# A change to a kernel

A Trainium2 kernel in raw Bass. Each change is traced through the code before it is run; then its result is given, and at the end why.

## The inputs

From the reference program:

~~~python
D_MODEL = 1024
BATCH = 1
SEQ = 2048
DEPTH = 1
N_MIXERS = 2
N_POOL_LAYERS = (DEPTH + N_MIXERS - 1) // N_MIXERS
N_LRU_LAYERS = DEPTH // N_MIXERS
N_META = 16
POOL_WINDOWS = (2, 4, 8, 16)
N_POOL_GROUPS = len(POOL_WINDOWS)
POOL_GROUP = D_MODEL // N_POOL_GROUPS
LRU_WIDTH = D_MODEL
LRU_HEADS = 4
LRU_HEAD_DIM = LRU_WIDTH // LRU_HEADS
LRU_C = 8.0
CONV_WIDTH = 4
CONV_LEFT = 1
N_DIRS = 2
N_EXPERTS = 16
CAPACITY_FACTOR = 2
D_EXPERT = 2048
RMS_EPS = 1e-6
kernel_name = "hybrid_pool_rglru_ec_moe_encoder"
_drawn_inputs = setup_inputs
def setup_inputs(seed: int = 0) -> dict:
    key = jax.random.key(seed)
    ks = jax.random.split(key, 20)
    f32 = jnp.float32
    nrm = lambda k, s: jax.random.normal(k, s, f32)
    R, H, hd = LRU_WIDTH, LRU_HEADS, LRU_HEAD_DIM
    a8 = jax.random.uniform(ks[12], (N_LRU_LAYERS, N_DIRS, R), f32, 0.9, 0.999)
    s = a8 ** (1.0 / LRU_C)
    lam = jnp.log(s) - jnp.log1p(-s)
    return {
        "x": nrm(ks[0], (BATCH, SEQ, D_MODEL)),
        "meta_tokens": nrm(ks[1], (N_META, D_MODEL)),
        "norm_mix": 1.0 + 0.02 * nrm(ks[2], (DEPTH, D_MODEL)),
        "norm_ffn": 1.0 + 0.02 * nrm(ks[3], (DEPTH, D_MODEL)),
        "norm_final": 1.0 + 0.02 * nrm(ks[4], (D_MODEL,)),
        "pool_w": nrm(ks[5], (N_POOL_LAYERS, N_POOL_GROUPS, POOL_GROUP, POOL_GROUP)) * POOL_GROUP ** -0.5,
        "pool_scale": 1.0 + 0.02 * nrm(ks[6], (N_POOL_LAYERS, D_MODEL)),
        "lru_w_in": nrm(ks[7], (N_LRU_LAYERS, D_MODEL, 2 * R)) * D_MODEL ** -0.5,
        "lru_conv_w": nrm(ks[8], (N_LRU_LAYERS, CONV_WIDTH, R)) * CONV_WIDTH ** -0.5,
        "lru_conv_b": 0.01 * nrm(ks[9], (N_LRU_LAYERS, R)),
        "lru_w_gates": nrm(ks[10], (N_LRU_LAYERS, N_DIRS, 2, H, hd, hd)) * hd ** -0.5,
        "lru_b_gates": 0.01 * nrm(ks[11], (N_LRU_LAYERS, N_DIRS, 2, H, hd)),
        "lru_lambda": lam,
        "lru_w_out": nrm(ks[13], (N_LRU_LAYERS, R, D_MODEL)) * R ** -0.5,
        "router_w": nrm(ks[14], (DEPTH, D_MODEL, N_EXPERTS)) * D_MODEL ** -0.5,
        "moe_w_gate": nrm(ks[15], (DEPTH, N_EXPERTS, D_MODEL, D_EXPERT)) * D_MODEL ** -0.5,
        "moe_w_up": nrm(ks[16], (DEPTH, N_EXPERTS, D_MODEL, D_EXPERT)) * D_MODEL ** -0.5,
        "moe_w_down": nrm(ks[17], (DEPTH, N_EXPERTS, D_EXPERT, D_MODEL)) * D_EXPERT ** -0.5,
    }
def setup_inputs(seed=0):
    import zlib
    import numpy as np
    out = dict(_drawn_inputs(seed))
    spreads = {}
    factors = {'meta_tokens': 6.924,
     'norm_mix': 3.501,
     'norm_ffn': 4.969,
     'norm_final': 2.862,
     'pool_scale': 3.45}
    for name, (base, spread) in spreads.items():
        noise = np.random.default_rng([zlib.crc32(name.encode()), seed]).standard_normal(out[name].shape)
        drawn = base * np.exp(spread * noise) if base else spread * noise
        out[name] = __import__('jax').numpy.asarray(drawn.astype(out[name].dtype))
    for name, factor in factors.items():
        out[name] = (out[name] * factor).astype(out[name].dtype)
    return out
~~~

## The kernel

This version passes the check below. Parts that the changes do not touch are left out, as marked.

~~~python
from contextlib import ExitStack
import numpy as np
import concourse.bass as bass
from concourse import mybir
D = 1024
SEQ = 2048
META = 16
T = SEQ + META
NE = 16
CAP = 2 * T // NE
F = 2048
WINDOWS = (2, 4, 8, 16)
G = len(WINDOWS)
GD = D // G
EPS = 1e-6
P = 128
KD = D // P
KF = F // P
HALO = 8
STEP = P - 2 * HALO
NT = -(-(T - 2 * HALO) // STEP)
LAST = T - P
NC24 = 24
NEG_SLOT = -1000.0
SLOT0 = CAP // 2
NBITS = 30
TOK_BLOCKS = ((0, 128), (128, 128), (256, CAP - 256))
def tile_start(c):
    return min(STEP * c, LAST)
def tile_valid(c):
    lo = 0 if c == 0 else (HALO if c < NT - 1 else tile_start(NT - 2) + P - HALO - LAST)
    hi = P if c == NT - 1 else P - HALO
    return lo, hi
def constant_columns():
    cols = {}
    at = 0
    for name, n in (("pool", 3 * G * P), ("ident", P), ("tri", P), ("same_expert", P), ("first", NE),
                    ("slots", CAP), ("reset", NE * NT), ("valid", NT), ("valid_m1", NT),
                    ("tok_hi", NT), ("tok_lo", NT), ("bits", NBITS + 1)):
        cols[name] = (at, at + n)
        at += n
    return cols, at
def constants():
    cols, n = constant_columns()
    a = np.zeros((P, n), np.float32)
    def put(name, v):
        a[:, cols[name][0]:cols[name][1]] = np.asarray(v, np.float32).reshape(P, -1)
    pool = np.zeros((P, 3, G, P), np.float64)
# ... lines 49 to 56 left out
    put("pool", pool)
    put("ident", np.eye(P))
    k = np.arange(P)
    put("tri", k[:, None] < k[None, :])
    put("same_expert", (k[:, None] % NE) == (k[None, :] % NE))
    put("first", k[:, None] == np.arange(NE)[None, :])
    put("slots", np.broadcast_to(np.arange(CAP) - SLOT0, (P, CAP)))
    reset = np.ones((P, NE, NT))
    reset[:, :, 0] = 0
    put("reset", reset)
    valid = np.zeros((P, NT))
# ... lines 68 to 73 left out
    put("valid_m1", valid - 1)
    put("tok_hi", tok // 16)
    put("tok_lo", tok % 16)
    put("bits", np.broadcast_to(np.array([2.0 ** (NBITS - 1 - b) for b in range(NBITS)] + [0.0]),
                                (P, NBITS + 1)))
    return a
def encoder_kernel(nc: bass.Bass, x, meta_tokens, norm_mix, norm_ffn, norm_final, pool_w, pool_scale,
                   router_w, moe_w_gate, moe_w_up, moe_w_down, consts, out):
    f32, f32r = mybir.dt.float32, mybir.dt.float32r
    bf16, i32 = mybir.dt.bfloat16, mybir.dt.int32
    ALU = mybir.AluOpType
    ACT = mybir.ActivationFunctionType
    AX = mybir.AxisListType
    ds = bass.ds
    cols, NCONST = constant_columns()
    POOL_COLS = cols["pool"][1]
    h_acc = nc.dram_tensor("h_acc", [T, D], f32, kind="Internal").ap()
    u_rows = nc.dram_tensor("u_rows", [T, D], f32, kind="Internal").ap()
# ... lines 92 to 96 left out
    with ctx:
        def sb(name, shape, dt, where=ctx):
            return where.enter_context(nc.sbuf_tensor(name, shape, dt))
        def sem(name):
            return ctx.enter_context(nc.semaphore(name))
        raw = sb("raw", [P, 4, 8 * 256], f32)
        w_hi = sb("w_hi", [P, 4, 8, P], f32r)
        w_lo = sb("w_lo", [P, 4, 8, P], f32r)
# ... lines 105 to 107 left out
        slot = sb("slot", [P, NE + 1, 20], f32)
        vals = sb("vals", [P, NE + 1, 20, 5], bf16)
        listed = sb("listed", [P, 3, 5], f32)
        eps = sb("eps", [P, 1], f32)
        carrier = sb("carrier", [P, 2], f32)
        phase12 = ExitStack()
        cst = sb("cst", [P, NCONST], f32, phase12)
# ... lines 115 to 136 left out
        phase2 = ExitStack()
        lg = sb("lg", [P, NT, NE], f32, phase2)
        peak = sb("peak", [P, NT], f32, phase2)
        total = sb("total", [P, NT], f32, phase2)
        aff = sb("aff", [P, NC24, NE], f32, phase2)
        aff_t = sb("aff_t", [P, 3 * P], f32, phase2)
        above = sb("above", [P, 3 * P], f32, phase2)
        count = sb("count", [P, 1], f32, phase2)
        bits_i = sb("bits_i", [P, NBITS + 1], i32, phase2)
        miss = sb("miss", [P, 1], i32, phase2)
        cand = sb("cand", [P, 1], i32, phase2)
        thr_diag = sb("thr_diag", [P, NE], f32, phase2)
        thr = sb("thr", [P, NE], f32, phase2)
        picked = sb("picked", [P, 2, NT, NE], bf16, phase2)
        tile_tot = sb("tile_tot", [P, 2, NE, NT], f32, phase2)
        tile_cum = sb("tile_cum", [P, 2, NE, NT], f32, phase2)
        need = sb("need", [P, NE], f32, phase2)
        rank = sb("rank", [P, 2, NE, NT], f32, phase2)
        chosen = sb("chosen", [P, NE, NT], f32, phase2)
        place = sb("place", [P, NE, NT], f32, phase2)
        rest = sb("rest", [P, NE, NT], f32, phase2)
        phase2.close()
        phase12.close()
        idx = sb("idx", [P, 3], i32)
# ... lines 161 to 165 left out
        picks = sb("picks", [P, 20, CAP], bf16)
# ... lines 167 to 175 left out
        bank = ctx.enter_context(nc.psum_tensor("bank", [P, 8, 512], f32))
        def const(name):
            a, b = cols[name]
            return cst[:, a:b]
        def quarter_view(s, half):
            return raw[:, s, :].rearrange("p (k f) -> p k f", k=8)[:, :, half * P:(half + 1) * P]
        def two_banks(b):
            return bank[:, b:b + 2, :].rearrange("p a b -> p (a b)")
        loaded_pool = sem("loaded_pool")
        loaded_pw = sem("loaded_pw")
        loaded_c = sem("loaded_c")
# ... lines 187 to 194 left out
        setup_p = sem("setup_p")
# ... lines 196 to 211 left out
        route_v = sem("route_v")
        shifted = sem("shifted")
        exped = sem("exped")
        aff_turned = sem("aff_turned")
        aff_t_done = sem("aff_t_done")
        counted = sem("counted")
        summed = sem("summed")
        thr_ready = sem("thr_ready")
        thr_spread = sem("thr_spread")
        picked_done = sem("picked_done")
        prefixed = sem("prefixed")
        split_hi = sem("split_hi")
        split_lo = sem("split_lo")
        picks_done = sem("picks_done")
# ... lines 226 to 246 left out
        fin_loaded = [sem(f"fin_loaded{s}") for s in range(4)]
        fin_stored = [sem(f"fin_stored{s}") for s in range(4)]
        block = ctx.enter_context(nc.Block())
        SMALL = 5
        QE = 48
        NFIN = SEQ // P
        FIRST, TURNS, BODY = 3, 3, 4
        def upto(i0, j, a):
            return i0 + a + 1 + BODY * j
        def turn(i0, j, a, ring):
            return (i0 + a) // ring + 1 + (BODY // ring) * j
        @block.sync
        def _(sp):
            def load_tile(t, s, rows=None):
                src = x2[ds(STEP * t - META, P), :] if rows is None else rows
                sp.dma_start(h_in[:, s, :], src).then_inc(loaded_h[s], 16)
            sp.dma_start(h_in[0:META, 0, :], meta_tokens).then_inc(loaded_h[0], 16)
            sp.dma_start(h_in[META:P, 0, :], x2[0:P - META, :]).then_inc(loaded_h[0], 16)
            sp.dma_start(cst[:, 0:POOL_COLS], consts[:, 0:POOL_COLS]).then_inc(loaded_pool, 16)
            sp.dma_start(pw[:], pool_w[0].rearrange("g (k p) d -> p (g k) d", p=P)).then_inc(loaded_pw, 16)
            sp.dma_start(pscale[:], pool_scale[0].partition_broadcast(P)).then_inc(loaded_pw, 16)
# ... lines 268 to 270 left out
            load_tile(2, 2)
            sp.dma_start(nffn[:], norm_ffn[0].partition_broadcast(P)).then_inc(loaded_c, 16)
            sp.dma_start(rw[:], router_w[0].rearrange("(k p) e -> p k e", p=P)).then_inc(loaded_c, 16)
            sp.dma_start(ident[:], consts[:, cols["ident"][0]:cols["ident"][1]]).then_inc(loaded_c, 16)
            load_tile(3, 3)
            sp.dma_start(cst[:, POOL_COLS:], consts[:, POOL_COLS:]).then_inc(loaded_c, 16)
            sp.dma_start(nfin[:], norm_final.partition_broadcast(P)).then_inc(loaded_c, 16)
            def tile_out(i0, j, load=None):
                if isinstance(j, int):
                    lo, hi = tile_valid(i0)
                    row0 = tile_start(i0)
                else:
                    lo, hi = HALO, P - HALO
                    row0 = STEP * i0 + (BODY * STEP) * j
                s = i0 % 2
                sp.wait_ge(mixed, upto(i0, j, 0))
                sp.dma_start(h_acc[ds(row0 + lo, hi - lo), :], h_mid[lo:hi, s, :]).then_inc(stored_h[s], 16)
                if load is not None:
                    load(i0 + 4 + BODY * j, i0 % 4)
                sp.wait_ge(normed, upto(i0, j, 0))
                sp.dma_start(u_rows[ds(row0 + lo, hi - lo), :], u_out[lo:hi, s, :]).then_inc(stored_u[s], 16)
            def load_last_tile(t, s):
                load_tile(t, s, x2[LAST - META:SEQ, :])
# ... lines 294 to 298 left out
            def load_piece(view, e, c, s, down=False):
                src = view[e, :, :, c * 256:(c + 1) * 256] if not down else view
                sp.dma_start(raw[:, s, :].rearrange("p (k f) -> p k f", k=8), src).then_inc(loaded_w[s], 16)
            for n, view in enumerate((gate_v, up_v, gate_v, up_v)):
                load_piece(view, 0, n // 2, n)
            for i in range(FIRST - 1 + BODY * TURNS, NT):
                tile_out(i, 0, load_last_tile if i + 4 == NT - 1 else None)
            def gate_up_pieces(e, col, at):
                for n, view in enumerate((gate_v, up_v, gate_v, up_v)):
                    sp.wait_ge(split_lo, at + 2 * n)
                    src = view[ds(e, 1), :, :, ds(col + 256 * (n // 2), 256)]
                    sp.dma_start(raw[:, n, :].rearrange("p (k f) -> p k f", k=8),
                                 src.rearrange("o p k f -> (o p) k f"))\
                      .then_inc(loaded_w[n], 16)
            def expert_pieces(n):
                with sp.Fori(1, 4) as b:
                    gate_up_pieces(n, 512 * b, QE * n + 8 * b - 6)
                for m in range(8):
                    sp.wait_ge(split_lo, QE * n + 32 + 2 * m - 6)
                    src = down_v[ds(n, 1), :, (m % 2) * 8:(m % 2) * 8 + 8, (m // 2) * 256:(m // 2) * 256 + 256]
                    sp.dma_start(raw[:, m % 4, :].rearrange("p (k f) -> p k f", k=8),
                                 src.rearrange("o p k f -> (o p) k f"))\
                      .then_inc(loaded_w[m % 4], 16)
# ... lines 322 to 325 left out
            for n, view in enumerate((gate_v, up_v)):
                sp.wait_ge(split_lo, QE * NE - 6 + 2 * n)
                load_piece(view, 0, 0, n)
            sp.wait_ge(scattered, 48 * NE)
            sp.wait_ge(split_lo, QE * NE + 3)
            def load_final(r, s):
                sp.dma_start(raw[:, s, 0:D], h_acc[ds(512 * r + META + P * s, P), :]).then_inc(fin_loaded[s], 16)
            def store_final(r, s):
                sp.wait_ge(fin_scaled, 4 * r + s + 1)
                sp.dma_start(out[0, ds(512 * r + P * s, P), :], raw[:, s, D:2 * D]).then_inc(fin_stored[s], 16)
            for s in range(4):
                load_final(0, s)
# ... lines 338 to 346 left out
        def _(pool):
            nc.gpsimd.memset(carrier[:], 0.0).then_inc(carrier_set, 1)
            pool.wait_ge(carrier_set, 1)
            nc.gpsimd.memset(ones[:], 1.0).then_inc(setup_p, 1)
            nc.gpsimd.memset(ones_b[:], 1.0).then_inc(setup_p, 1)
            nc.gpsimd.memset(slot[:], NEG_SLOT).then_inc(setup_p, 1)
            nc.gpsimd.memset(vals[:], 0.0).then_inc(setup_p, 1)
            nc.gpsimd.memset(listed[:], 0.0).then_inc(setup_p, 1)
            pool.wait_ge(loaded_c, 16 * SMALL)
            nc.gpsimd.tensor_copy(tri_b[:], const("tri")).then_inc(setup_p, 1)
            nc.gpsimd.tensor_copy(iota[:], const("slots")).then_inc(setup_p, 1)
            def carry_wait():
                nc.gpsimd.tensor_tensor(carrier[:, 0:1], carrier[:, 1:2], carrier[:, 1:2], ALU.mult)\
                  .then_inc(carrier_set, 1)
            def gather():
                for b, (_, n) in enumerate(TOK_BLOCKS):
                    pool.indirect_dma_start(x_rows[0:n, b, :], None, u_rows,
                                            bass.IndirectOffsetOnAxis(ap=idx[0:n, b:b + 1], axis=0))\
                        .then_inc(gathered, 16)
            for s in range(2):
                tiles = len(range(s, NT, 2))
                pool.wait_ge(stored_u[s], 16 * tiles)
                pool.wait_ge(stored_h[s], 16 * tiles)
            pool.wait_ge(list_v, 5)
            gather()
            with pool.Fori(0, NE) as n:
                pool.wait_ge(list_v, 5 * n + 10)
                pool.wait_ge(carrier_set, 2 * n + 1)
                pool.wait_ge(x_turned, 8 * n + 8)
                carry_wait()
                gather()
                pool.wait_ge(y_rows_done, 6 * n + 6)
                pool.wait_ge(list_kept, 2 * n + 2)
                pool.wait_ge(carrier_set, 2 * n + 2)
                pool.wait_ge(scattered, 48 * n)
                carry_wait()
                for b, (_, k) in enumerate(TOK_BLOCKS):
# ... lines 384 to 387 left out
        def _(act):
            def root(dst, src, done):
                nc.scalar.activation(dst, src, ACT.Sqrt, bias=eps[:, 0:1], scale=1.0 / D).then_inc(done, 1)
            nc.scalar.preload_act_table(ACT.Sqrt)
            act.wait_ge(setup_v, 1)
            def square_in(i0, j, a):
                s = (i0 + a) % 4
                act.wait_ge(loaded_h[s], 16 * turn(i0, j, a, 4) + (16 if s == 0 else 0))
                if upto(i0, 0, a - 4) > 0:
                    act.wait_ge(rooted1, upto(i0, j, a - 4))
                nc.scalar.activation(squares[:], h_in[:, s, :], ACT.Square,
                                     accum_out=ss1[:, s:s + 1]).then_inc(squared1, 1)
                act.wait_ge(squared1, upto(i0, j, a))
                root(rms1[:, s:s + 1], ss1[:, s:s + 1], rooted1)
            def step(i0, j):
                def here(a):
                    return i0 + a in range(NT) or not isinstance(j, int)
# ... lines 405 to 441 left out
            def split_ahead(n, block, q):
                a = q + 3
                piece = a // 2
                act.wait_ge(loaded_w[piece % 4], 16 * (piece // 4 + 1) + 16 * (6 * n + block))
                act.wait_ge(quarters, QE * n + 8 * block + a - 3)
                nc.scalar.activation(w_hi[:, a % 4], quarter_view(piece % 4, a % 2), ACT.Copy)\
                  .then_inc(split_hi, 1)
            def round_x(k, done):
                act.wait_ge(x_turned, done)
                nc.scalar.activation(x_hi[:, k], bank[:, 4 + k % 4, 0:CAP], ACT.Copy).then_inc(x_hi_done, 1)
# ... lines 452 to 498 left out
        def _(dve):
            nc.vector.memset(eps[:], EPS).then_inc(setup_v, 1)
            def make_band(i0, j, a):
                s = (i0 + a) % 4
                kind = 1 if not isinstance(j, int) else {0: 0, NT - 1: 2}.get(i0 + a, 1)
                dve.wait_ge(rooted1, upto(i0, j, a))
                nc.vector.reciprocal(inv1[:, s:s + 1], rms1[:, s:s + 1]).then_inc(inverted1, 1)
                dve.wait_ge(inverted1, upto(i0, j, a))
                if upto(i0, 0, a - 2) > 0:
                    dve.wait_ge(pooled, upto(i0, j, a - 2))
                nc.vector.tensor_scalar(band[:, s % 2, :], const("pool")[:, kind * G * P:(kind + 1) * G * P],
                                        inv1[:, s:s + 1], None, ALU.mult).then_inc(banded, 1)
            def step(i0, j):
                def here(a):
                    return i0 + a in range(NT) or not isinstance(j, int)
# ... lines 514 to 542 left out
            for k in range(KD):
                g = k // 2
                nc.vector.scalar_tensor_tensor(out=pw[:, k, :], in0=pw[:, k, :], scalar=nmix[:, k:k + 1],
                                               in1=pscale[:, g * GD:(g + 1) * GD], op0=ALU.mult,
                                               op1=ALU.mult).then_inc(weights_scaled, 1)
            for k in range(0, KD, 4):
                dve.wait_ge(weights_hi, k // 4 + 1)
                nc.vector.tensor_tensor(pw_lo[:, k:k + 4], pw[:, k:k + 4], pw_hi[:, k:k + 4].bitcast(f32),
                                        ALU.subtract).then_inc(pw_split, 1)
            for i in range(-1, FIRST):
                if i == 1:
                    dve.wait_ge(loaded_c, 16 * SMALL)
                step(i, 0)
            with dve.Fori(0, TURNS) as j:
# ... lines 557 to 560 left out
            chain = [0]
            def link(ins):
                chain[0] += 1
                ins.then_inc(route_v, 1)
                dve.wait_ge(route_v, chain[0])
            def over_experts(ap):
                return ap.unsqueeze(2).broadcast_to([P, NT, NE])
            def by_expert(ap):
                return ap.rearrange("p c e -> p e c")
            dve.wait_ge(setup_p, 7)
            dve.wait_ge(routed, NT)
            logits = bank[:, 6, 0:NT * NE].rearrange("p (c e) -> p c e", e=NE)
            link(nc.vector.memset(aff[:], -1.0))
            link(nc.vector.tensor_reduce(peak[:], logits, AX.X, ALU.max))
            nc.vector.tensor_tensor(lg[:], logits, over_experts(peak[:]), ALU.subtract).then_inc(shifted, 1)
            link(nc.vector.tensor_copy(bits_i[:], const("bits")))
            link(nc.vector.tensor_copy(cand[:], bits_i[:, 0:1]))
            dve.wait_ge(exped, 1)
            link(nc.vector.tensor_reduce(total[:], lg[:], AX.X, ALU.add))
            link(nc.vector.reciprocal(total[:], total[:]))
            link(nc.vector.tensor_tensor(lg[:], lg[:], over_experts(total[:]), ALU.mult))
            link(nc.vector.tensor_tensor(lg[:], lg[:], over_experts(const("valid")), ALU.mult))
            nc.vector.tensor_tensor(aff[:, 0:NT, :], lg[:], over_experts(const("valid_m1")), ALU.add)\
              .then_inc(aff_turned, 1)
            dve.wait_ge(aff_t_done, 1)
            link(nc.vector.tensor_copy(aff_t[:], bank[:, 7, 0:3 * P]))
            with dve.Fori(0, NBITS) as b:
                dve.wait_ge(route_v, b + chain[0])
                nc.vector.tensor_scalar(above[:], aff_t[:], cand[:, 0:1].bitcast(f32), None, ALU.is_ge,
                                        ALU.add, accum_out=count[:, 0:1]).then_inc(counted, 1)
                dve.wait_ge(summed, b + 1)
                nc.vector.tensor_scalar(miss[:], bank[:, 5, 0:1], CAP - 0.5, const("bits")[:, ds(b, 1)],
                                        ALU.is_lt, ALU.mult).then_inc(thr_ready, 1)
                dve.wait_ge(thr_ready, b + 1)
                nc.vector.scalar_tensor_tensor(out=cand[:], in0=cand[:], scalar=bits_i[:, ds(b + 1, 1)],
                                               in1=miss[:], op0=ALU.bitwise_xor,
                                               op1=ALU.bitwise_xor).then_inc(route_v, 1)
            chain[0] += NBITS
            dve.wait_ge(route_v, chain[0])
            nc.vector.tensor_scalar(thr_diag[:], const("first"), cand[:, 0:1].bitcast(f32), None, ALU.mult)\
              .then_inc(thr_ready, 1)
            dve.wait_ge(thr_spread, 1)
            link(nc.vector.tensor_copy(thr[:], bank[:, 5, 0:NE]))
            thr_b = thr[:].unsqueeze(1).broadcast_to([P, NT, NE])
            nc.vector.tensor_tensor(picked[:, 0], aff[:, 0:NT, :], thr_b, ALU.is_gt).then_inc(picked_done, 1)
            nc.vector.tensor_tensor(picked[:, 1], aff[:, 0:NT, :], thr_b, ALU.is_equal).then_inc(picked_done, 1)
            part_of = [vals[:, 0:NE, 0:NT, 2 + k].rearrange("p e c -> p c e") for k in range(3)]
            link(nc.vector.tensor_copy(part_of[0], aff[:, 0:NT, :]))
            link(nc.vector.tensor_tensor(lg[:], aff[:, 0:NT, :], part_of[0], ALU.subtract))
            link(nc.vector.tensor_copy(part_of[1], lg[:]))
            link(nc.vector.tensor_tensor(lg[:], lg[:], part_of[1], ALU.subtract))
            link(nc.vector.tensor_copy(part_of[2], lg[:]))
            for k, name in enumerate(("tok_hi", "tok_lo")):
                link(nc.vector.tensor_copy(vals[:, 0:NE, 0:NT, k],
                                           const(name).unsqueeze(1).broadcast_to([P, NE, NT])))
            dve.wait_ge(prefixed, 4)
            for k in range(2):
                pre = bank[:, k, 0:NT * NE].rearrange("p (c e) -> p e c", e=NE)
                tot = bank[:, 2 + k, 0:NT * NE].rearrange("p (c e) -> p e c", e=NE)
                link(nc.vector.tensor_copy(tile_tot[:, k], tot))
                link(nc.vector.tensor_tensor_scan(tile_cum[:, k].rearrange("p e c -> p (e c)"), const("reset"),
                                                  tile_tot[:, k].rearrange("p e c -> p (e c)"), 0.0,
                                                  ALU.mult, ALU.add))
                link(nc.vector.tensor_tensor(rank[:, k], tile_cum[:, k], tile_tot[:, k], ALU.subtract))
                link(nc.vector.tensor_tensor(rank[:, k], pre, rank[:, k], ALU.add))
            link(nc.vector.tensor_scalar(need[:], tile_cum[:, 0, :, NT - 1], -1.0, float(CAP), ALU.mult, ALU.add))
            need_b = need[:].unsqueeze(2).broadcast_to([P, NE, NT])
            link(nc.vector.tensor_tensor(chosen[:], rank[:, 1], need_b, ALU.is_lt))
            link(nc.vector.tensor_tensor(chosen[:], chosen[:], by_expert(picked[:, 1]), ALU.mult))
            link(nc.vector.tensor_tensor(chosen[:], chosen[:], by_expert(picked[:, 0]), ALU.add))
            link(nc.vector.tensor_tensor(place[:], rank[:, 1], need_b, ALU.min))
            link(nc.vector.tensor_tensor(place[:], place[:], rank[:, 0], ALU.add))
            link(nc.vector.scalar_tensor_tensor(out=place[:], in0=place[:], scalar=-NEG_SLOT - SLOT0,
                                                in1=chosen[:], op0=ALU.add, op1=ALU.mult))
            link(nc.vector.tensor_scalar(slot[:, 0:NE, 0:NT], place[:], NEG_SLOT, None, ALU.add))
            def pick(e, c0):
                for c in range(5):
                    src = slot[:, ds(e, 1), ds(c0 + c, 1)].rearrange("p a b -> p (a b)")
                    nc.vector.tensor_scalar(picks[:, ds(c0 + c, 1), :], iota[:].unsqueeze(1), src, None,
                                            ALU.is_equal).then_inc(picks_done, 1)
            def read_list(m):
                dve.wait_ge(listed_ps, m + 1)
                nc.vector.tensor_copy(listed[:, 0:2], bank[:, 6, 0:10].rearrange("p (b v) -> p b v", v=5))\
                  .then_inc(list_v, 1)
                nc.vector.tensor_copy(listed[0:2, 2], bank[0:2, 6, 10:15]).then_inc(list_v, 1)
                dve.wait_ge(list_v, 5 * m + 2)
                nc.vector.tensor_tensor(part[:], listed[:, :, 4], listed[:, :, 3], ALU.add).then_inc(list_v, 1)
                dve.wait_ge(gathered, 48 * m)
                nc.vector.scalar_tensor_tensor(out=idx[:], in0=listed[:, :, 0], scalar=16.0,
                                               in1=listed[:, :, 1], op0=ALU.mult, op1=ALU.add)\
                  .then_inc(list_v, 1)
                dve.wait_ge(list_v, 5 * m + 4)
                nc.vector.tensor_tensor(gates[:], part[:], listed[:, :, 2], ALU.add).then_inc(list_v, 1)
            def split_rest(q, a):
                dve.wait_ge(split_hi, q + 1)
                nc.vector.tensor_tensor(w_lo[:, a % 4], quarter_view(a // 2 % 4, a % 2),
                                        w_hi[:, a % 4].bitcast(f32), ALU.subtract).then_inc(split_lo, 1)
            def rest_of_x(k, count_):
                dve.wait_ge(x_hi_done, count_)
                nc.vector.tensor_tensor(x_lo[:, k], bank[:, 4 + k % 4, 0:CAP], x_hi[:, k].bitcast(f32),
                                        ALU.subtract).then_inc(x_lo_done, 1)
            for a in range(3):
                split_rest(a, a)
            for c0 in (0, 5, 10, 15):
                pick(0, c0)
            read_list(0)
            for k in range(KD):
                rest_of_x(k, k + 1)
            with dve.Fori(0, NE) as n:
                with dve.Fori(0, 4) as b:
                    for q in range(8):
                        fc = 2 * (q // 4) + q % 2
                        if q % 4 >= 2:
                            dve.wait_ge(quarters, QE * n + 8 * b + q + 1)
                            dve.wait_ge(silu_done, KF * n + 4 * b + fc + 1)
                            nc.vector.tensor_tensor(hid[:, fc % 2], silu[:, fc], bank[:, q % 4, 0:CAP],
                                                    ALU.mult).then_inc(hid_done, 1)
                        split_rest(QE * n + 8 * b + q + 3, q + 3)
                        if q % 4 >= 2:
# ... lines 680 to 709 left out
        def _(pe):
            def mm(dst, lhs, rhs, start, stop):
                return nc.tensor.matmul(dst, lhs, rhs, start=start, stop=stop)
            def turn_block(dst, src):
                n = src.shape[0]
                return nc.tensor.matmul(dst, src, ident[0:n, 0:n], is_transpose=True, start=True, stop=True)
            def step(i0, j):
                def here(a):
                    return i0 + a in range(NT) or not isinstance(j, int)
# ... lines 719 to 757 left out
            for i in range(-1, FIRST):
                if i == 2:
                    pe.wait_ge(loaded_c, 16 * SMALL)
                step(i, 0)
            with pe.Fori(0, TURNS) as j:
                for r in range(BODY):
                    step(FIRST + r, j)
            for i in range(FIRST + BODY * TURNS, NT + 3):
                step(i, 0)
            pe.wait_ge(setup_p, 7)
            pe.wait_ge(aff_turned, 1)
            for b in range(3):
                last = turn_block(bank[:, 7, b * P:(b + 1) * P],
                                  aff[:, 8 * b:8 * b + 8, :].rearrange("p c e -> p (c e)"))
            last.then_inc(aff_t_done, 1)
            with pe.Fori(0, NBITS) as b:
                pe.wait_ge(counted, b + 1)
                mm(bank[:, 5, 0:1], const("same_expert"), count[:, 0:1], True, True).then_inc(summed, 1)
            pe.wait_ge(thr_ready, NBITS + 1)
            mm(bank[:, 5, 0:NE], ones[:], thr_diag[:], True, True).then_inc(thr_spread, 1)
            for k in range(2):
                pe.wait_ge(picked_done, k + 1)
                src = picked[:, k].rearrange("p c e -> p (c e)")
                mm(bank[:, k, 0:NT * NE], tri_b[:], src, True, True).then_inc(prefixed, 1)
                mm(bank[:, 2 + k, 0:NT * NE], ones_b[:], src, True, True).then_inc(prefixed, 1)
            def make_list(e, m):
                pe.wait_ge(picks_done, 20 * m + 20)
                pe.wait_ge(y_rows_done, 6 * m if isinstance(m, int) else 6 * m - 6)
                for b, (s0, n) in enumerate(TOK_BLOCKS):
                    for c in range(NT):
                        v = vals[:, ds(e, 1), c, :].rearrange("p a v -> p (a v)")
                        last = mm(bank[0:n, 6, 5 * b:5 * b + 5], picks[:, c, s0:s0 + n], v, c == 0, c == NT - 1)
                last.then_inc(listed_ps, 1)
            def turn_x(k, m):
                if k < 4:
                    if k == 2:
                        pe.wait_ge(list_v, 5 * m + 2)
                else:
                    pe.wait_ge(x_lo_done, 8 * m + k - 3)
                for b, (s0, n) in enumerate(TOK_BLOCKS):
                    last = turn_block(bank[:, 4 + k % 4, s0:s0 + n], x_rows[0:n, b, k * P:(k + 1) * P])
                last.then_inc(x_turned, 1)
            def products(dst, slot4, rhs_hi, rhs_lo, start, stop):
                for k in range(8):
                    mm(dst, w_hi[:, slot4, k], rhs_hi[:, k], start and k == 0, False)
                    mm(dst, w_hi[:, slot4, k], rhs_lo[:, k], False, False)
                    last = mm(dst, w_lo[:, slot4, k], rhs_hi[:, k], False, stop and k == 7)
                return last
            make_list(0, 0)
            pe.wait_ge(gathered, 48)
            for k in range(KD):
                turn_x(k, 0)
            with pe.Fori(0, NE) as n:
                with pe.Fori(0, 4) as b:
                    done = KF * n + 4 * b
                    for q in range(8):
                        fc = 2 * (q // 4) + q % 2
                        pe.wait_ge(split_lo, QE * n + 8 * b + q + 1)
                        dst = bank[:, q % 4, 0:CAP]
                        if q == 0:
# ... lines 818 to 824 left out
                for q in range(16):
                    m = 2 * (q // 4) + q % 2
                    first_half = q % 4 < 2
                    pe.wait_ge(split_lo, QE * n + 32 + q + 1)
                    pe.wait_ge(hid_lo_done, KF * n + (8 if q < 2 else KF))
                    if first_half:
# ... lines 831 to 856 left out
_INS = ["x", "meta_tokens", "norm_mix", "norm_ffn", "norm_final", "pool_w", "pool_scale", "router_w",
        "moe_w_gate", "moe_w_up", "moe_w_down"]
def kernel(**inputs):
# ... lines 860 to 863 left out
    for name in _INS:
        a = np.ascontiguousarray(inputs[name])
        arrays[f"in_{name}"] = a
        args.append(nc.dram_tensor(f"in_{name}", a.shape, mybir.dt.from_np(a.dtype), kind="ExternalInput").ap())
    table = constants()
    arrays["in_consts"] = table
    args.append(nc.dram_tensor("in_consts", table.shape, mybir.dt.float32, kind="ExternalInput").ap())
    args.append(nc.dram_tensor("out_0", (1, SEQ, D), mybir.dt.float32, kind="ExternalOutput").ap())
# ... lines 872 to 875 left out
~~~

## The check

Each version is built for the chip and then run in the instruction-level simulator with its race detector on. The run must end, and the outputs must be finite and agree with the reference within bounds. A version can fail by a data race, a semaphore race, a deadlock, NaN or inf, wrong values, a read of memory that it has not written, or a refusal by the build. The simulator fills memory that was never written with NaN and refuses most reads of bytes that still belong to an earlier tile.

## Change 1, to the kernel above

~~~diff
--- before.py
+++ after.py
@@ -24,6 +24,7 @@
 NEG_SLOT = -1000.0
 SLOT0 = CAP // 2
 NBITS = 30
+PAIRS = NBITS // 2
 TOK_BLOCKS = ((0, 128), (128, 128), (256, CAP - 256))
 def tile_start(c):
     return min(STEP * c, LAST)
@@ -36,7 +37,7 @@
     at = 0
     for name, n in (("pool", 3 * G * P), ("ident", P), ("tri", P), ("same_expert", P), ("first", NE),
                     ("slots", CAP), ("reset", NE * NT), ("valid", NT), ("valid_m1", NT),
-                    ("tok_hi", NT), ("tok_lo", NT), ("bits", NBITS + 1)):
+                    ("tok_hi", NT), ("tok_lo", NT), ("worth", 3 * PAIRS), ("offsets", 4 * (PAIRS + 1))):
         cols[name] = (at, at + n)
         at += n
     return cols, at
@@ -57,7 +58,7 @@
     put("pool", pool)
     put("ident", np.eye(P))
     k = np.arange(P)
-    put("tri", k[:, None] < k[None, :])
+    put("tri", -(k[:, None] >= k[None, :]).astype(np.float32))
     put("same_expert", (k[:, None] % NE) == (k[None, :] % NE))
     put("first", k[:, None] == np.arange(NE)[None, :])
     put("slots", np.broadcast_to(np.arange(CAP) - SLOT0, (P, CAP)))
@@ -74,8 +75,9 @@
     put("valid_m1", valid - 1)
     put("tok_hi", tok // 16)
     put("tok_lo", tok % 16)
-    put("bits", np.broadcast_to(np.array([2.0 ** (NBITS - 1 - b) for b in range(NBITS)] + [0.0]),
-                                (P, NBITS + 1)))
+    low = 4.0 ** np.arange(PAIRS - 1, -1, -1)
+    put("worth", np.broadcast_to(low[:, None] * [1, 3, 1], (P, PAIRS, 3)))
+    put("offsets", np.broadcast_to(np.append(low, 0)[:, None] * [0, 1, 2, 3], (P, PAIRS + 1, 4)))
     return a
 def encoder_kernel(nc: bass.Bass, x, meta_tokens, norm_mix, norm_ffn, norm_final, pool_w, pool_scale,
                    router_w, moe_w_gate, moe_w_up, moe_w_down, consts, out):
@@ -140,21 +142,21 @@
         total = sb("total", [P, NT], f32, phase2)
         aff = sb("aff", [P, NC24, NE], f32, phase2)
         aff_t = sb("aff_t", [P, 3 * P], f32, phase2)
-        above = sb("above", [P, 3 * P], f32, phase2)
-        count = sb("count", [P, 1], f32, phase2)
-        bits_i = sb("bits_i", [P, NBITS + 1], i32, phase2)
-        miss = sb("miss", [P, 1], i32, phase2)
-        cand = sb("cand", [P, 1], i32, phase2)
+        above = sb("above", [P, 3, 3 * P], f32, phase2)
+        count = sb("count", [P, 3], f32, phase2)
+        offsets = sb("offsets", [P, 4 * (PAIRS + 1)], i32, phase2)
+        flips = sb("flips", [P, 3], i32, phase2)
+        base = sb("base", [P, 1], i32, phase2)
+        cand = sb("cand", [P, 4], i32, phase2)
         thr_diag = sb("thr_diag", [P, NE], f32, phase2)
         thr = sb("thr", [P, NE], f32, phase2)
-        picked = sb("picked", [P, 2, NT, NE], bf16, phase2)
-        tile_tot = sb("tile_tot", [P, 2, NE, NT], f32, phase2)
+        picked = sb("picked", [P, 2, NE, NT], bf16, phase2)
         tile_cum = sb("tile_cum", [P, 2, NE, NT], f32, phase2)
         need = sb("need", [P, NE], f32, phase2)
         rank = sb("rank", [P, 2, NE, NT], f32, phase2)
         chosen = sb("chosen", [P, NE, NT], f32, phase2)
         place = sb("place", [P, NE, NT], f32, phase2)
-        rest = sb("rest", [P, NE, NT], f32, phase2)
+        rest = sb("rest", [P, NT, NE], f32, phase2)
         phase2.close()
         phase12.close()
         idx = sb("idx", [P, 3], i32)
@@ -219,6 +221,7 @@
         thr_ready = sem("thr_ready")
         thr_spread = sem("thr_spread")
         picked_done = sem("picked_done")
+        vals_done = sem("vals_done")
         prefixed = sem("prefixed")
         split_hi = sem("split_hi")
         split_lo = sem("split_lo")
@@ -355,6 +358,10 @@
             pool.wait_ge(loaded_c, 16 * SMALL)
             nc.gpsimd.tensor_copy(tri_b[:], const("tri")).then_inc(setup_p, 1)
             nc.gpsimd.tensor_copy(iota[:], const("slots")).then_inc(setup_p, 1)
+            pool.wait_ge(setup_p, 7)
+            for k, name in enumerate(("tok_hi", "tok_lo")):
+                nc.gpsimd.tensor_copy(vals[:, 0:NE, 0:NT, k],
+                                      const(name).unsqueeze(1).broadcast_to([P, NE, NT])).then_inc(vals_done, 1)
             def carry_wait():
                 nc.gpsimd.tensor_tensor(carrier[:, 0:1], carrier[:, 1:2], carrier[:, 1:2], ALU.mult)\
                   .then_inc(carrier_set, 1)
@@ -363,6 +370,20 @@
                     pool.indirect_dma_start(x_rows[0:n, b, :], None, u_rows,
                                             bass.IndirectOffsetOnAxis(ap=idx[0:n, b:b + 1], axis=0))\
                         .then_inc(gathered, 16)
+            for a in range(3):
+                pool.wait_ge(split_hi, a + 1)
+                nc.gpsimd.tensor_tensor(w_lo[:, a], quarter_view(a // 2, a % 2), w_hi[:, a].bitcast(f32),
+                                        ALU.subtract).then_inc(split_lo, 1)
+            pool.wait_ge(aff_turned, 1)
+            src = aff[:, 0:NT, :]
+            for k in range(3):
+                dst = vals[:, 0:NE, 0:NT, 2 + k].rearrange("p e c -> p c e")
+                nc.gpsimd.tensor_copy(dst, src).then_inc(vals_done, 1)
+                if k < 2:
+                    pool.wait_ge(vals_done, 3 + 2 * k)
+                    nc.gpsimd.tensor_tensor(rest[:], src, dst, ALU.subtract).then_inc(vals_done, 1)
+                    pool.wait_ge(vals_done, 4 + 2 * k)
+                    src = rest[:]
             for s in range(2):
                 tiles = len(range(s, NT, 2))
                 pool.wait_ge(stored_u[s], 16 * tiles)
@@ -570,69 +591,72 @@
             dve.wait_ge(setup_p, 7)
             dve.wait_ge(routed, NT)
             logits = bank[:, 6, 0:NT * NE].rearrange("p (c e) -> p c e", e=NE)
-            link(nc.vector.memset(aff[:], -1.0))
             link(nc.vector.tensor_reduce(peak[:], logits, AX.X, ALU.max))
             nc.vector.tensor_tensor(lg[:], logits, over_experts(peak[:]), ALU.subtract).then_inc(shifted, 1)
-            link(nc.vector.tensor_copy(bits_i[:], const("bits")))
-            link(nc.vector.tensor_copy(cand[:], bits_i[:, 0:1]))
+            link(nc.vector.memset(aff[:, NT:NC24, :], -1.0))
+            link(nc.vector.tensor_copy(offsets[:], const("offsets")))
+            link(nc.vector.tensor_copy(cand[:], offsets[:, 0:4]))
             dve.wait_ge(exped, 1)
             link(nc.vector.tensor_reduce(total[:], lg[:], AX.X, ALU.add))
             link(nc.vector.reciprocal(total[:], total[:]))
+            link(nc.vector.tensor_tensor(total[:], total[:], const("valid"), ALU.mult))
             link(nc.vector.tensor_tensor(lg[:], lg[:], over_experts(total[:]), ALU.mult))
-            link(nc.vector.tensor_tensor(lg[:], lg[:], over_experts(const("valid")), ALU.mult))
             nc.vector.tensor_tensor(aff[:, 0:NT, :], lg[:], over_experts(const("valid_m1")), ALU.add)\
               .then_inc(aff_turned, 1)
             dve.wait_ge(aff_t_done, 1)
             link(nc.vector.tensor_copy(aff_t[:], bank[:, 7, 0:3 * P]))
-            with dve.Fori(0, NBITS) as b:
-                dve.wait_ge(route_v, b + chain[0])
-                nc.vector.tensor_scalar(above[:], aff_t[:], cand[:, 0:1].bitcast(f32), None, ALU.is_ge,
-                                        ALU.add, accum_out=count[:, 0:1]).then_inc(counted, 1)
+            with dve.Fori(0, PAIRS) as b:
+                dve.wait_ge(route_v, 2 * b + chain[0])
+                for k in range(3):
+                    nc.vector.tensor_scalar(above[:, k], aff_t[:], cand[:, k + 1:k + 2].bitcast(f32), None,
+                                            ALU.is_ge, ALU.add, accum_out=count[:, k:k + 1]).then_inc(counted, 1)
                 dve.wait_ge(summed, b + 1)
-                nc.vector.tensor_scalar(miss[:], bank[:, 5, 0:1], CAP - 0.5, const("bits")[:, ds(b, 1)],
-                                        ALU.is_lt, ALU.mult).then_inc(thr_ready, 1)
+                nc.vector.scalar_tensor_tensor(out=flips[:], in0=bank[:, 5, 0:3], scalar=CAP - 0.5,
+                                               in1=const("worth")[:, ds(3 * b, 3)], op0=ALU.is_ge,
+                                               op1=ALU.mult).then_inc(thr_ready, 1)
                 dve.wait_ge(thr_ready, b + 1)
-                nc.vector.scalar_tensor_tensor(out=cand[:], in0=cand[:], scalar=bits_i[:, ds(b + 1, 1)],
-                                               in1=miss[:], op0=ALU.bitwise_xor,
+                nc.vector.scalar_tensor_tensor(out=base[:], in0=cand[:, 0:1], scalar=flips[:, 0:1],
+                                               in1=flips[:, 1:2], op0=ALU.bitwise_xor,
                                                op1=ALU.bitwise_xor).then_inc(route_v, 1)
-            chain[0] += NBITS
+                dve.wait_ge(route_v, 2 * b + chain[0] + 1)
+                nc.vector.scalar_tensor_tensor(out=cand[:], in0=offsets[:, ds(4 * b + 4, 4)],
+                                               scalar=base[:, 0:1], in1=flips[:, 2:3].broadcast_to([P, 4]),
+                                               op0=ALU.bitwise_xor, op1=ALU.bitwise_xor).then_inc(route_v, 1)
+            chain[0] += 2 * PAIRS
             dve.wait_ge(route_v, chain[0])
             nc.vector.tensor_scalar(thr_diag[:], const("first"), cand[:, 0:1].bitcast(f32), None, ALU.mult)\
               .then_inc(thr_ready, 1)
             dve.wait_ge(thr_spread, 1)
             link(nc.vector.tensor_copy(thr[:], bank[:, 5, 0:NE]))
-            thr_b = thr[:].unsqueeze(1).broadcast_to([P, NT, NE])
-            nc.vector.tensor_tensor(picked[:, 0], aff[:, 0:NT, :], thr_b, ALU.is_gt).then_inc(picked_done, 1)
-            nc.vector.tensor_tensor(picked[:, 1], aff[:, 0:NT, :], thr_b, ALU.is_equal).then_inc(picked_done, 1)
-            part_of = [vals[:, 0:NE, 0:NT, 2 + k].rearrange("p e c -> p c e") for k in range(3)]
-            link(nc.vector.tensor_copy(part_of[0], aff[:, 0:NT, :]))
-            link(nc.vector.tensor_tensor(lg[:], aff[:, 0:NT, :], part_of[0], ALU.subtract))
-            link(nc.vector.tensor_copy(part_of[1], lg[:]))
-            link(nc.vector.tensor_tensor(lg[:], lg[:], part_of[1], ALU.subtract))
-            link(nc.vector.tensor_copy(part_of[2], lg[:]))
-            for k, name in enumerate(("tok_hi", "tok_lo")):
-                link(nc.vector.tensor_copy(vals[:, 0:NE, 0:NT, k],
-                                           const(name).unsqueeze(1).broadcast_to([P, NE, NT])))
+            thr_b = thr[:].unsqueeze(2).broadcast_to([P, NE, NT])
+            nc.vector.tensor_tensor(picked[:, 0], by_expert(aff[:, 0:NT, :]), thr_b, ALU.is_gt)\
+              .then_inc(picked_done, 1)
+            nc.vector.tensor_tensor(picked[:, 1], by_expert(aff[:, 0:NT, :]), thr_b, ALU.is_equal)\
+              .then_inc(picked_done, 1)
+            def find_slots(e0, e1):
+                n = (e1 - e0) * NT
+                span = slice(e0 * NT, e1 * NT)
+                es = slice(e0, e1)
+                for k in range(2):
+                    link(nc.vector.tensor_tensor_scan(tile_cum[:, k, es].rearrange("p e c -> p (e c)"),
+                                                      const("reset")[:, 0:n], bank[:, 2 + k, span], 0.0,
+                                                      ALU.mult, ALU.add))
+                for k in range(2):
+                    link(nc.vector.tensor_tensor(rank[:, k, es].rearrange("p e c -> p (e c)"), bank[:, k, span],
+                                                 tile_cum[:, k, es].rearrange("p e c -> p (e c)"), ALU.add))
+                link(nc.vector.tensor_scalar(need[:, es], tile_cum[:, 0, es, NT - 1], -1.0, float(CAP),
+                                             ALU.mult, ALU.add))
+                need_b = need[:, es].unsqueeze(2).broadcast_to([P, e1 - e0, NT])
+                link(nc.vector.tensor_tensor(chosen[:, es], rank[:, 1, es], need_b, ALU.is_lt))
+                link(nc.vector.tensor_tensor(chosen[:, es], chosen[:, es], picked[:, 1, es], ALU.mult))
+                link(nc.vector.tensor_tensor(chosen[:, es], chosen[:, es], picked[:, 0, es], ALU.add))
+                link(nc.vector.tensor_tensor(place[:, es], rank[:, 1, es], need_b, ALU.min))
+                link(nc.vector.tensor_tensor(place[:, es], place[:, es], rank[:, 0, es], ALU.add))
+                link(nc.vector.scalar_tensor_tensor(out=place[:, es], in0=place[:, es], scalar=-NEG_SLOT - SLOT0,
+                                                    in1=chosen[:, es], op0=ALU.add, op1=ALU.mult))
+                link(nc.vector.tensor_scalar(slot[:, es, 0:NT], place[:, es], NEG_SLOT, None, ALU.add))
             dve.wait_ge(prefixed, 4)
-            for k in range(2):
-                pre = bank[:, k, 0:NT * NE].rearrange("p (c e) -> p e c", e=NE)
-                tot = bank[:, 2 + k, 0:NT * NE].rearrange("p (c e) -> p e c", e=NE)
-                link(nc.vector.tensor_copy(tile_tot[:, k], tot))
-                link(nc.vector.tensor_tensor_scan(tile_cum[:, k].rearrange("p e c -> p (e c)"), const("reset"),
-                                                  tile_tot[:, k].rearrange("p e c -> p (e c)"), 0.0,
-                                                  ALU.mult, ALU.add))
-                link(nc.vector.tensor_tensor(rank[:, k], tile_cum[:, k], tile_tot[:, k], ALU.subtract))
-                link(nc.vector.tensor_tensor(rank[:, k], pre, rank[:, k], ALU.add))
-            link(nc.vector.tensor_scalar(need[:], tile_cum[:, 0, :, NT - 1], -1.0, float(CAP), ALU.mult, ALU.add))
-            need_b = need[:].unsqueeze(2).broadcast_to([P, NE, NT])
-            link(nc.vector.tensor_tensor(chosen[:], rank[:, 1], need_b, ALU.is_lt))
-            link(nc.vector.tensor_tensor(chosen[:], chosen[:], by_expert(picked[:, 1]), ALU.mult))
-            link(nc.vector.tensor_tensor(chosen[:], chosen[:], by_expert(picked[:, 0]), ALU.add))
-            link(nc.vector.tensor_tensor(place[:], rank[:, 1], need_b, ALU.min))
-            link(nc.vector.tensor_tensor(place[:], place[:], rank[:, 0], ALU.add))
-            link(nc.vector.scalar_tensor_tensor(out=place[:], in0=place[:], scalar=-NEG_SLOT - SLOT0,
-                                                in1=chosen[:], op0=ALU.add, op1=ALU.mult))
-            link(nc.vector.tensor_scalar(slot[:, 0:NE, 0:NT], place[:], NEG_SLOT, None, ALU.add))
+            find_slots(0, 1)
             def pick(e, c0):
                 for c in range(5):
                     src = slot[:, ds(e, 1), ds(c0 + c, 1)].rearrange("p a b -> p (a b)")
@@ -659,11 +683,10 @@
                 dve.wait_ge(x_hi_done, count_)
                 nc.vector.tensor_tensor(x_lo[:, k], bank[:, 4 + k % 4, 0:CAP], x_hi[:, k].bitcast(f32),
                                         ALU.subtract).then_inc(x_lo_done, 1)
-            for a in range(3):
-                split_rest(a, a)
             for c0 in (0, 5, 10, 15):
                 pick(0, c0)
             read_list(0)
+            find_slots(1, NE)
             for k in range(KD):
                 rest_of_x(k, k + 1)
             with dve.Fori(0, NE) as n:
@@ -770,21 +793,22 @@
                 last = turn_block(bank[:, 7, b * P:(b + 1) * P],
                                   aff[:, 8 * b:8 * b + 8, :].rearrange("p c e -> p (c e)"))
             last.then_inc(aff_t_done, 1)
-            with pe.Fori(0, NBITS) as b:
-                pe.wait_ge(counted, b + 1)
-                mm(bank[:, 5, 0:1], const("same_expert"), count[:, 0:1], True, True).then_inc(summed, 1)
-            pe.wait_ge(thr_ready, NBITS + 1)
+            with pe.Fori(0, PAIRS) as b:
+                pe.wait_ge(counted, 3 * b + 3)
+                mm(bank[:, 5, 0:3], const("same_expert"), count[:], True, True).then_inc(summed, 1)
+            pe.wait_ge(thr_ready, PAIRS + 1)
             mm(bank[:, 5, 0:NE], ones[:], thr_diag[:], True, True).then_inc(thr_spread, 1)
             for k in range(2):
                 pe.wait_ge(picked_done, k + 1)
-                src = picked[:, k].rearrange("p c e -> p (c e)")
+                src = picked[:, k].rearrange("p e c -> p (e c)")
                 mm(bank[:, k, 0:NT * NE], tri_b[:], src, True, True).then_inc(prefixed, 1)
                 mm(bank[:, 2 + k, 0:NT * NE], ones_b[:], src, True, True).then_inc(prefixed, 1)
             def make_list(e, m):
-                pe.wait_ge(picks_done, 20 * m + 20)
                 pe.wait_ge(y_rows_done, 6 * m if isinstance(m, int) else 6 * m - 6)
                 for b, (s0, n) in enumerate(TOK_BLOCKS):
                     for c in range(NT):
+                        if b == 0 and c % 5 == 0:
+                            pe.wait_ge(picks_done, 20 * m + c + 5)
                         v = vals[:, ds(e, 1), c, :].rearrange("p a v -> p (a v)")
                         last = mm(bank[0:n, 6, 5 * b:5 * b + 5], picks[:, c, s0:s0 + n], v, c == 0, c == NT - 1)
                 last.then_inc(listed_ps, 1)
@@ -803,6 +827,7 @@
                     mm(dst, w_hi[:, slot4, k], rhs_lo[:, k], False, False)
                     last = mm(dst, w_lo[:, slot4, k], rhs_hi[:, k], False, stop and k == 7)
                 return last
+            pe.wait_ge(vals_done, 7)
             make_list(0, 0)
             pe.wait_ge(gathered, 48)
             for k in range(KD):
~~~

### Trace

1. Hunks in order.
 - `PAIRS = 15`. In `cst`, `bits` becomes `worth` (45 columns) and `offsets` (64). `tri` becomes minus (k >= m).
 - Phase-2 buffers: `above` [P,3,384], `count` [P,3], `offsets`, `flips`, `base`, `cand` [P,4], `picked` [P,2,NE,NT], `rest` [P,NT,NE]. `tile_tot` goes. New semaphore `vals_done`.
 - Pool takes over the token columns of `vals`, the first three `w_lo` splits and the three affinity parts.
 - DVE: radix-4 search, `aff` padding only, `valid` folded into `total`, and `find_slots(0, 1)` before `pick(0, ...)`. `find_slots(1, NE)` comes after `read_list(0)`. The three initial `split_rest` calls go.
 - PE: 15 search matmuls into `bank[:, 5, 0:3]`, expert-major `picked`, `picks_done` waited in fives, and `vals_done` >= 7.

2. Does the radix-4 step find the same threshold? `cand[0]` is the base and `cand[1..3]` are base plus 1, 2, 3 times 4^(14-b). `flips` is (count >= 257.5) times [1,3,1] times the digit. One pass gives 1, two give 1^3 = 2, three give 1^3^1 = 3. At b=0 the offsets are 0 to 3 times 4^14. At b=7 the slice is columns 32 to 35. At b=14 it is columns 60 to 63, all zero, so `cand[:, 0:1]` ends as the base. The largest candidate, 0x3FFFFFFF, is a finite float below 2. The largest worth, 3*4^14, is exact in fp32, so the Vector engine's fp32 arithmetic does not lose it. The digit algebra holds.

3. Semaphores of that loop. `counted` gains 3 per trip; PE waits `3 * b + 3`: 3, 24, 45. `summed` is b+1. `thr_ready` is b+1, with one more for `thr_diag`, and PE waits `PAIRS + 1` = 16. `route_v` gains 2; the waits are `2 * b + chain[0]` and that plus 1. `count` and `cand` are rewritten only after `summed`, `thr_ready` and the `route_v` waits, which cover their readers. `flips` uses one PSUM input and one SBUF input, which is legal.

4. Affinities. For an invalid row `total` becomes 0, so `lg` is 0 and adding `valid_m1` gives -1. The memset fills `aff[:, NT:NC24]`, and the final add fills 0 to NT-1. Every element PE transposes has a writer before `aff_turned`; `link` waits for the memset.

5. Ranks. The matmul with the new `tri_b` gives minus the count from row m on. Adding the inclusive tile sum leaves the exclusive prefix, as before. `const("reset")[:, 0:n]` begins with a zero, for n = 19 and for n = 285. Each scan takes `bank[:, 2 + k, span]` from PSUM and `reset` from SBUF. The arithmetic agrees, if `reset` still holds its values.

6. `vals_done`: the token copies give 2, k=0 copy 3, subtract 4, k=1 copy 5, subtract 6, k=2 copy 7. Waits are 3, 4, 5, 6, then PE's 7. `rest` is written at 4 before it is read. All operands are in SBUF, as GpSimd needs.

7. Can the mixed writers of `split_lo` miscount? Pool gives 1 to 3 before its gather. DVE's first `split_rest` follows `rest_of_x`, which follows `x_hi_done`, `x_turned` and `gathered`. The Trainium skill describes GpSimd's queue as FIFO, but warns that consecutive Pool instructions are no barrier between cores; the intervening Pool `vals_done` waits are on later instructions. ACT's initial splits are left out. No deciding fault is printed here.

8. PE's finer waits: 20m+5, +10, +15, +20 at c = 0, 5, 10, 15. `pick` issues columns 0 to 19 in that order, so each group is written before it is used. `vals` and `slot` are persistent and expert 0's slots are ready.

9. Are PSUM banks 0 to 3 intact for `find_slots(1, NE)`? `make_list` writes bank 6 and `turn_x` writes banks 4 to 7. The expert products that write bank 0 need `x_lo`, which DVE makes after `find_slots(1, NE)`; their q == 0 wait is left out. The prefixes should survive by that path.

10. Is the SBUF that `find_slots(1, NE)` reads still owned? `phase2.close()` and `phase12.close()` precede `idx = sb("idx", [P, 3], i32)`, so `idx`, `picks` and the unseen names around them take the space freed from `cst` on. In the old code every use of `cst` and phase 2 came before `pick(0, ...)` and the first gather. Now fifteen experts are processed after both.

11. Offsets within `cst`, which opens phase12: pool 1536 columns, ident, tri and same_expert to 1920, first to 1936, slots to 2194, reset to 2498. So `reset` is bytes 8776 to 9991 from the start of the freed space. The whole `cst` is 2683 columns, 10732 bytes. `picked` is the other old input still needed; `tile_cum`, `rank`, `chosen` and `place` are live temporaries, in a phase-2 region of about 19 KiB.

12. Which new writes run in that window? `pick(0, ...)` writes `picks`, 20*258*2 = 10320 bytes. Pool passes `pool.wait_ge(list_v, 5)` and issues `gather()` into `x_rows`, at least 3*1024*4 = 12288 bytes. ACT's `round_x` writes `x_hi`, 8*258*4 = 8256 bytes, once `x_turned` rises. `list_v` reaches 5 at the last instruction of `read_list(0)`, just before `find_slots(1, NE)`. Neither the gather nor `round_x` waits on `route_v`, and `find_slots` waits on neither.

13. Exact places of `x_rows` and `x_hi` are left out; `picks` stands after `idx` and five unseen lines. If `x_rows` precedes `picks`, behind small buffers, it covers 8776 to 9991, and the gather overwrites `reset` unordered with the scan. If `picks` itself covers them, the overwrite is ordered by `listed_ps` and the late scan reads overwritten bytes, while a gather over the scratch is still unordered. Only large, later-written buffers filling the first tens of KiB would avoid it. `iota`, `vals` and `slot` are outside; `reset` and `picked` were not moved.

14. A second exposure: Pool still reads `aff` and `rest` for `vals`, while `pick(0, ...)` has no wait on `vals_done`. If `picks` overlies them, that is unordered too.

15. Weighing: counts and arithmetic hold. The certain fact is that phase-2 work now runs after the reuse of its space has begun; the exact overlap rests on unseen lines. The likely first failure is an unordered access between the gather or `round_x` and `find_slots(1, NE)`, with wrong values behind it. The forecast is a data race.

Verdict before the run: it fails with a data race (chance of passing: 35 in 100).

### Result

The version failed with a data race.

~~~text
RaceCondition: Single-core race (core 0)
WRITE(picks) without proper synchronization with prior op READ(cst) which is Pool instruction #13, but this WRITE is only synchronized with Pool instructions through #12.
Prior Instruction I-509 :  PL TensorCopy wait:S[setup_p]>=7 out=[dt.bfloat16@vals_set:[[1700, 128], [100, 16], [5, 19]]] in=[dt.float32@cst_set+2536:[[2683, 128], [0, 16], [1, 19]]]  update:S[vals_done]++1
Current Instruction I-1553 : DVE TensorScalarPtr out=[dt.bfloat16@picks_set+4902:[[5160, 128], [1, 258]]] in=[dt.bfloat16@iota_set:[[258, 128], [1, 258]], dt.float32@slot_set+19:[[340, 128], [1, 1]]] op0=AluOpType.is_equal reverse0=False op1=AluOpType.bypass reverse1=False apply_transpose=False is_tensor_scalar_addr=False is_scalar_tensor_tensor=False is_tensor_tensor_scan=False negate_second_output=False  update:S[picks_done]++1
~~~

## Trying a fix

Step 14 foresaw the missing wait: `picks` column 19 (4902/258) overlays `cst` column 2536, `tok_hi`, read by Pool I-509. `vals_done` >= 7 before `pick(0, ...)` orders this. Steps 11 to 13 leave late `find_slots(1, NE)` reading overwritten `reset`; it must precede `pick`.

~~~diff
--- before.py
+++ after.py
@@ -657,5 +657,6 @@
                 link(nc.vector.tensor_scalar(slot[:, es, 0:NT], place[:, es], NEG_SLOT, None, ALU.add))
             dve.wait_ge(prefixed, 4)
-            find_slots(0, 1)
+            find_slots(0, NE)
+            dve.wait_ge(vals_done, 7)
             def pick(e, c0):
                 for c in range(5):
@@ -687,5 +688,4 @@
                 pick(0, c0)
             read_list(0)
-            find_slots(1, NE)
             for k in range(KD):
                 rest_of_x(k, k + 1)
~~~

All seven `vals_done` increments now precede the first `picks` write, and one call ends every DVE read of `reset` and `picked` before it. The gather and `round_x` follow through `list_v`, `gathered` and `x_turned`. PE already needed `vals_done` 7, and the new wait likely adds no cycle. The span of 304 fits `reset`. Remaining risk lies in left-out ACT splits, or in Pool's write of `rest` over phase-1 space whose last users are not printed; a pass is more likely. Chance of passing: 82 in 100.

The patched version passed the check.

The pass confirms that the wait and the earlier slot work together suffice for the check; neither hunk was tested alone, and the patched version was not run on a chip. The patch cures the ordering fault, and ends the late reads of `reset` too. The reported read needs only the token copies to be waited for; `>= 7` also waits for the affinity parts. It gives up the split by expert: slot work for the other fifteen experts no longer comes after `read_list(0)`. The forecast's remarks on ACT's splits and phase-1 users were guesses at left-out lines.

## Why change 1 failed

A buffer whose space is reused needs each old access to the shared bytes ordered before the new writer. The rule comes from the message; the Trainium skill says engines run in parallel unless a semaphore orders them, so a chip has the hazard too, though the Pool copy likely finishes long before. Before the change DVE made the token copies itself, and `link` made it wait for each. The wait on `setup_p` stops just short of the moved copies, and PE's wait reaches DVE through `listed_ps`, after `pick`.

The second rule: inputs of work placed after the reuse must lie outside the bytes that the new writers touch before the work reads them. The overwriting of `reset` would alone harm a chip (not run).

The trace in hindsight. The forecast was right, but the first-ranked cause was not the reported one. Step 14 came nearest: "`pick(0, ...)` has no wait on `vals_done`" is the missing wait, yet it named only `aff` and `rest`. If the buffers stand in the order of the code, the overlap taken below ends `picks` before both, so the pair it named did not clash. Step 15's "between the gather or `round_x` and `find_slots(1, NE)`" is not the pair that the run reported.

Step 13 rested on left-out lines. The reported overlap, taken by bytes, needs `picks` to start less than 416 bytes after `cst`, so `picks` covers `reset`: its case of ordered overwriting holds. Whether the gather or `round_x` hits the scratch stays open. In the patched version the question falls away, since all slot work ends before `pick(0, ...)`.

To carry over. When work on buffers whose space is later reused moves to another engine, list each old access and check that every new writer of the same bytes is ordered after its completion, by its own wait or an explicit drain, or through other engines' waits. Work moved later past such a writer needs its inputs kept out of the bytes written, or has to stay in front of it.
